# A change to a kernel

A Trainium2 kernel in Tile. Each change is traced through the code before it is run; then its result is given, and at the end why.

## The inputs

From the reference program:

~~~python
D_MODEL = 2048
BATCH = 1
SEQ = 256
DEPTH = 2
N_MIXERS = 2
N_S5_LAYERS = (DEPTH + N_MIXERS - 1) // N_MIXERS
N_ATTN_LAYERS = DEPTH // N_MIXERS
S5_GROUP = 16
S5_GROUPS = D_MODEL // S5_GROUP
S5_STATE = 64
S5_DIRS = 2
S5_DT_MIN = 1e-3
S5_DT_MAX = 1e-1
HEAD_DIM = 64
N_Q_HEADS = D_MODEL // HEAD_DIM
N_KV_HEADS = 4
GQA_GROUP = N_Q_HEADS // N_KV_HEADS
WINDOW = 128
BLOCK = 128
ROPE_THETA = 10000.0
D_FF = 4 * D_MODEL
NORM_EPS = 1e-6
NEG_INF = -1e30
kernel_name = "hybrid_s5_swa_sqrelu_encoder"
~~~

The reference program's inputs, by name, type and shape:

~~~text
x: float32 [1, 256, 2048]
positions: int32 [1, 256]
s5_norm: float32 [1, 2048]
s5_a_re: float32 [1, 2, 128, 64]
s5_a_im: float32 [1, 2, 128, 64]
s5_log_step: float32 [1, 2, 128]
s5_b_re: float32 [1, 2, 128, 64, 16]
s5_b_im: float32 [1, 2, 128, 64, 16]
s5_c_re: float32 [1, 2, 128, 16, 64]
s5_c_im: float32 [1, 2, 128, 16, 64]
s5_d: float32 [1, 2048]
s5_w_glu_a: float32 [1, 2048, 2048]
s5_w_glu_b: float32 [1, 2048, 2048]
attn_norm: float32 [1, 2048]
attn_w_qkv: float32 [1, 2048, 2560]
attn_q_gain: float32 [1, 64]
attn_k_gain: float32 [1, 64]
attn_sink: float32 [1, 32]
attn_w_o: float32 [1, 2048, 2048]
mlp_norm: float32 [2, 2048]
mlp_w_up: float32 [2, 2048, 8192]
mlp_w_down: float32 [2, 8192, 2048]
~~~

## The kernel

This version passes the check below. Parts that the changes do not touch are left out, as marked.

~~~python
import math
from contextlib import ExitStack
import numpy as np
import concourse.bass as bass
import concourse.tile as tile
from concourse import mybir
from concourse.masks import make_identity
F32 = mybir.dt.float32
F32R = mybir.dt.float32r
I32 = mybir.dt.int32
AF = mybir.ActivationFunctionType
ALU = mybir.AluOpType
AX = mybir.AxisListType
P = 128
D = 2048
L = 256
FF = 8192
G = 128
T = 4
NC = L // T
KT = D // P
EPS = 1e-6
KQ = ((1, 2, 3, 0), (0, 1, 2, 3))
NEG = -1e30
class Arena:
    def __init__(self, pool, bounds):
        self.pool, self.live = pool, {}
        self.slots = [[lo, hi, None, None] for lo, hi in zip(bounds, bounds[1:])]
    def get(self, name, shape, dtype=F32, top=False, at=None, lo=0):
        size = -(-int(np.prod(shape)) // 32) * 32
        kind = F32R if dtype == F32R else F32
        fits = []
        for s in self.slots:
            regs = sorted(r for r in self.live.values() if s[0] <= r[0] < s[1])
            if regs and s[2] != kind:
                continue
            end = max(s[0], lo)
            for a, b in regs + [(s[1], s[1])]:
                if at is not None:
                    if end <= at and at + size <= a:
                        fits.append((s, at))
                elif a - end >= size:
                    fits.append((s, a - size if top else end))
                end = max(end, b)
        assert fits and name not in self.live, (name, size, at, self.live)
        s, at = fits[-1 if top else 0]
        if s[2] != kind:
            tag = "slot%d" % s[0]
            s[2], s[3] = kind, self.pool.tile([P, s[1] - s[0]], kind, name=tag, tag=tag)
        self.live[name] = (at, at + size)
        at -= s[0]
        v = s[3][:, at:at + int(np.prod(shape))]
        if dtype != kind:
            v = v.bitcast(dtype)
        if len(shape) > 1:
            ax = "abcdef"[:len(shape)]
            v = v.rearrange("p (%s) -> p %s" % (" ".join(ax), " ".join(ax)), **dict(zip(ax, shape)))
        return v
    def free(self, *names):
        for n in names:
            for k in [k for k in self.live if k == n or k.startswith(n + "#")]:
                del self.live[k]
    def ring(self, name, n, shape, dtype=F32, at=None, lo=0):
        size = -(-int(np.prod(shape)) // 32) * 32
        return Ring([self.get("%s#%d" % (name, i), shape, dtype, at=None if at is None else at + i * size, lo=lo)
                     for i in range(n)])
class Ring:
    def __init__(self, tiles):
        self.tiles, self.i = tiles, -1
    def next(self):
        self.i = (self.i + 1) % len(self.tiles)
        return self.tiles[self.i]
class Scope:
    def __init__(self, ar, name, bufs, lo=0):
        self.ar, self.name, self.bufs, self.rings, self.lo = ar, name, bufs, {}, lo
    def reserve(self, name, n, dtype=F32, bufs=None):
        if name not in self.rings:
            self.rings[name] = self.ar.ring(self.name + "." + name, bufs or self.bufs, [n],
                                            F32R if dtype == F32R else F32, lo=self.lo)
    def tile(self, shape, dtype, name, bufs=None):
        n = int(np.prod(shape[1:]))
        self.reserve(name, n, dtype, bufs)
        t = self.rings[name].next()[:, :n]
        if dtype not in (F32, F32R):
            t = t.bitcast(dtype)
        if len(shape) > 2:
            ax = "abcdef"[:len(shape) - 1]
            t = t.rearrange("p (%s) -> p %s" % (" ".join(ax), " ".join(ax)), **dict(zip(ax, shape[1:])))
        return t
    def close(self):
        for n in self.rings:
            self.ar.free(self.name + "." + n)
def interleave(main, *others):
    others = [[g, r, 0.0] for g, r in others]
    for _ in main:
        for o in list(others):
            o[2] += o[1]
            while o[2] >= 1:
                o[2] -= 1
                if next(o[0], o) is o:
                    others.remove(o)
                    break
    for o in others:
        for _ in o[0]:
            pass
def later(g, n):
    for _ in range(n):
        yield
    yield from g
def drain(g):
    for _ in g:
        pass
class Kernel:
    def __init__(self, ctx, tc, d):
        self.ctx, self.tc, self.nc, self.d = ctx, tc, tc.nc, d
        nc = tc.nc
        self.const = ctx.enter_context(tc.tile_pool(name="const", bufs=1))
        self.ps = ctx.enter_context(tc.tile_pool(name="ps", bufs=8, space=bass.MemoryType.PSUM))
        self.dram = ctx.enter_context(tc.tile_pool(name="dram", bufs=8, space=bass.MemoryType.DRAM))
        self.small = ctx.enter_context(tc.tile_pool(name="small", bufs=2))
        self.ident = self.const.tile([P, P], F32, name="ident")
        make_identity(nc, self.ident)
        self.ones = self.const.tile([P, P], F32, name="ones")
        nc.vector.memset(self.ones, 1.0)
        self.ar = Arena(self.const, [0, 7168, 13312, 15360, 19456, 23552, 31744, 39936, 44032, 48128, 49664, 52224])
    def bank(self, shape=None):
        return self.ps.tile(shape or [P, 512], F32, name="bank")
    def rsqrt_steps(self, y, v, n):
        e = self.nc.vector
        hv = self.small.tile([P, n], F32, name="rs_h")
        t = self.small.tile([P, n], F32, name="rs_t")
        e.tensor_scalar(y.bitcast(I32), v.bitcast(I32), -0.5, 1597463007.0, op0=ALU.mult, op1=ALU.add)
        e.tensor_scalar_mul(hv, v, -0.5)
        for _ in range(3):
            if n == 1:
                e.scalar_tensor_tensor(t, y, y[:, 0:1], hv, op0=ALU.mult, op1=ALU.mult)
            else:
                e.tensor_mul(t, y, y)
                e.tensor_mul(t, t, hv)
            yield
            self.rs = e.scalar_tensor_tensor(y, t, 1.5, y, op0=ALU.add, op1=ALU.mult)
            yield
    def rsqrt(self, y, v, n):
        drain(self.rsqrt_steps(y, v, n))
    def exp_steps(self, out, x, n, pool):
        v = self.nc.vector
        k = pool.tile([P, n], F32, name="ex_k")
        r = pool.tile([P, n], F32, name="ex_r")
        e = pool.tile([P, n], I32, name="ex_e")
        xc = pool.tile([P, n], F32, name="ex_x")
        v.tensor_scalar(xc, x, -87.0, 88.0, op0=ALU.max, op1=ALU.min)
        yield
        v.tensor_scalar(k, xc, 1.4426950408889634, 12582912.0, op0=ALU.mult, op1=ALU.add)
        yield
        v.tensor_scalar_add(k, k, -12582912.0)
        yield
        v.scalar_tensor_tensor(r, k, -0.693359375, xc, op0=ALU.mult, op1=ALU.add)
        yield
        v.scalar_tensor_tensor(r, k, 2.12194440e-4, r, op0=ALU.mult, op1=ALU.add)
        yield
        v.tensor_scalar(e, k, 127.0, 8388608.0, op0=ALU.add, op1=ALU.mult)
        yield
        c = [1.0 / math.factorial(i) for i in range(9)]
        v.tensor_scalar(out, r, c[8], None, op0=ALU.mult)
        yield
        for i in range(7, 0, -1):
            v.scalar_tensor_tensor(out, out, c[i], r, op0=ALU.add, op1=ALU.mult)
            yield
        v.scalar_tensor_tensor(out, out, 1.0, e.bitcast(F32), op0=ALU.add, op1=ALU.mult)
        yield
    def sincos_steps(self, s, c, x, n, pool):
        nc, v = self.nc, self.nc.vector
        k = pool.tile([P, n], F32, name="sc_k")
        r = pool.tile([P, n], F32, name="sc_r")
        h = pool.tile([P, n], F32, name="sc_h")
        v.tensor_scalar(k, x, 1.0 / (2 * math.pi), 12582912.0, op0=ALU.mult, op1=ALU.add)
        yield
        v.tensor_scalar_add(k, k, -12582912.0)
        yield
        c1, c2 = 6.28125, 0.00193500518798828125
        c3 = 2 * math.pi - c1 - c2
        v.scalar_tensor_tensor(r, k, -c1, x, op0=ALU.mult, op1=ALU.add)
        yield
        v.scalar_tensor_tensor(r, k, -c2, r, op0=ALU.mult, op1=ALU.add)
        yield
        v.scalar_tensor_tensor(r, k, -c3, r, op0=ALU.mult, op1=ALU.add)
        yield
        v.tensor_scalar(r, r, -3.1415925, 3.1415925, op0=ALU.max, op1=ALU.min)
        yield
        nc.scalar.activation(s, r, AF.Sin)
        yield
        nc.scalar.activation(h, r, AF.Sin, scale=0.5)
        yield
        v.scalar_tensor_tensor(h, h, -2.0, h, op0=ALU.mult, op1=ALU.mult)
        yield
        v.tensor_scalar_add(c, h, 1.0)
        yield
    def sincos(self, *a):
        drain(self.sincos_steps(*a))
    def cmul(self, e, o, a, b, t):
        e.tensor_mul(t[0], a[0], b[0])
        e.tensor_mul(t[1], a[1], b[1])
        e.tensor_sub(o[0], t[0], t[1])
        e.tensor_mul(t[0], a[0], b[1])
        e.tensor_mul(t[1], a[1], b[0])
        e.tensor_add(o[1], t[0], t[1])
    def s5_setup(self):
        nc, d, ar = self.nc, self.d, self.ar
        v, g, a, pe = nc.vector, nc.gpsimd, nc.scalar, nc.tensor
        prm = ar.get("prm", [3, G], at=45568)
        nc.sync.dma_start(prm, d["prm"])
        xc = ar.get("xc", [2, 32, T, 16], at=0)
        for h in range(2):
            nc.sync.dma_start(xc[:, h], d["xc"][:, h])
        gn = ar.get("gn", [2, 512], at=13312)
        dd = ar.get("dd", [P], at=4096)
        nc.scalar.dma_start(dd, d["dd"])
        nc.scalar.dma_start(gn, d["gn"])
        self.msk = ar.get("msk", [16], at=48128)
        self.dcol = ar.get("dcol", [32], at=48160)
        nc.scalar.dma_start(self.msk, d["dmask"])
        nc.scalar.dma_start(self.dcol, d["dcol"])
# ... lines 223 to 230 left out
        rstd = self.small.tile([P, T], F32, name="rstd")
        def norm():
            ss = tp.tile([P, 2, T], F32, name="ss")
            for h in range(2):
                for t in range(T):
                    a.activation(sq[:, :32], xc[:, h, :, t, :], AF.Square, accum_out=ss[:, h, t:t + 1])
                yield
            sps = self.bank()
            for h in range(2):
                pe.matmul(sps[:, :T], lhsT=dd, rhs=ss[:, h], start=(h == 0), stop=(h == 1))
            ms = tp.tile([P, T], F32, name="ms")
# ... lines 242 to 246 left out
        def scale(h):
            for t in range(T):
                xb = xc[:, h, :, t, :].rearrange("p g (o c) -> p g o c", o=1).broadcast_to([P, 32, 2, 16])
                o = u2[h].rearrange("p g x (t c) -> p g x t c", t=T)[:, :, :, t, :]
                a.mul(o, xb, rstd[:, t:t + 1])
                yield
        def utrans(h):
            for i in range(0, 32, 4):
                yield
                b = self.bank()
                for j in range(4):
                    pe.transpose(b[:, j * P:(j + 1) * P], u2[h][:, i + j].rearrange("p x c -> p (x c)"), self.ident)
                a.copy(self.u[h][:, i:i + 4].rearrange("p g r c -> p (g r c)"), b)
        def u_scale():
            with self.tc.issue_after(self.evac.ins):
                drain(scale(1))
            ar.free("xc")
        def u_trans(h):
            drain(utrans(h))
            ar.free("u2%d" % h)
        def tables():
            are, aim, lst = prm[:, 0], prm[:, 1], prm[:, 2]
            step, mag, xr, xi, sn, cs = (tp.tile([P, G], F32, name=n) for n in ("step", "mag", "xr", "xi", "sn", "cs"))
            lam = self.lam = tb.tile([P, 2, 5, G], F32, name="lam")
            t2 = self.t2 = tb.tile([P, 2, 5, G], F32, name="t2")
# ... lines 272 to 281 left out
        def powers():
# ... lines 283 to 291 left out
            H = P // 2
# ... lines 293 to 302 left out
            a.copy(self.lsc[:, 2], lam[:, 1, 4])
        interleave(tables(), (later(norm(), 12), 0.5))
        drain(self.rsqrt_steps(rstd, self.ms, T))
        drain(scale(0))
# ... lines 307 to 309 left out
        def out_tables():
            H = P // 2
# ... lines 312 to 314 left out
            den, nr = (tp.tile([P, G], F32, name=n) for n in ("step", "mag"))
            f = tb.tile([P, 2, G], F32, name="f")
# ... lines 317 to 331 left out
            fl = tb.tile([P, 2, 5, G], F32, name="fl")
# ... lines 333 to 343 left out
        self.u_trans = u_trans
        return out_tables, u_scale, (tp, tb)
    def s5_a(self, h):
        nc, d = self.nc, self.d
        v, g, a, pe = nc.vector, nc.gpsimd, nc.scalar, nc.tensor
        H = P // 2
        e = v if h == 0 else g
        u, tab = self.u[h], self.tab
        def statein(b, pin):
            for i in range(0, 8, 4):
                bk = self.bank()
                for j in range(4):
                    gl = b * 8 + i + j
# ... lines 357 to 363 left out
                self.evac = a.copy(o, bk.rearrange("p (r g k) -> p r g k", r=2, g=4))
        prev = None
        for b in range(8):
            g0 = h * 64 + b * 8
            bc = self.r_bca.next()
            nc.sync.dma_start(bc, d["bca"][h * 8 + b])
            bs = self.r_bs.next()
            e.tensor_add(bs, bc[:, 0], bc[:, 1])
            q = self.r_q.next()
            for k, src in ((0, bc[:, 1]), (1, bs), (2, bc[:, 0])):
                tb = tab[:, k, :, g0:g0 + 8].rearrange("p t (g o) -> p g t o", o=1).broadcast_to([P, 8, T, 16])
                sb = src.rearrange("p g (o c) -> p g o c", o=1).broadcast_to([P, 8, T, 16])
                e.tensor_mul(q[:, :, k], tb, sb)
                yield
            pin = self.r_pin.next()
            for i in range(0, 8, 2):
                bk = self.bank()
                for j in range(2):
                    qf = q[:, i + j].rearrange("p k t c -> p (k t c)")
# ... lines 383 to 389 left out
                yield
            if prev is not None:
                if b == 1:
                    self.u_trans(h)
# ... lines 394 to 399 left out
    def s5_lambda(self):
        self.lb = self.bank()[:, :384].rearrange("p (k g) -> p k g", k=3)
        self.nc.scalar.copy(self.lb, self.lsc)
    def s5_scan(self, h, after=None):
        v = self.nc.vector
        st, y = self.st[h], self.y[h]
        lb = self.lb[:, :, h * 64:(h + 1) * 64]
        lr, li = lb[:, 0:1].broadcast_to([P, 2, 64]), lb[:, 1:3]
        x = self.bank()[:, :128].rearrange("p (r g) -> p r g", r=2)
        for k in range(1, NC):
            with self.tc.issue_after(after.ins) if after and k == 1 else ExitStack():
# ... lines 411 to 415 left out
    def s5_expand_steps(self, e, h, b, at):
        nc, d = self.nc, self.d
        g0 = h * 64 + b * 8
        bc = (self.r_bcv if e is nc.vector else self.r_bc).next()
        nc.sync.dma_start(bc, d["cp"][h * 8 + b])
        E = self.ex[h, b] = self.ar.get("E%d%d" % (h, b), [8, 10, 16], at=at)
# ... lines 422 to 430 left out
    def s5_expand(self, *a):
        drain(self.s5_expand_steps(*a))
    def s5_kern(self, h, b):
        nc, d = self.nc, self.d
        g = nc.gpsimd
        u = h * 8 + b
        bp = self.r_bp.next()
        nc.sync.dma_start(bp, d["bp"][u])
        E = self.ex[h, b]
        bk = self.bank()
        for j in range(8):
            q, c = j % 4, j // 4 * 160
            nc.tensor.matmul(bk[q * 32:(q + 1) * 32, c:c + 160], lhsT=bp[:, j],
                             rhs=E[:, j].rearrange("p s c -> p (s c)"), start=True, stop=True)
        md = self.r_md.next()
        mb = self.msk.rearrange("p (o c) -> p o c", o=1).broadcast_to([P, 2, 16])
        db = self.dcol[:, u * 2:u * 2 + 2].rearrange("p (g o) -> p g o", o=1).broadcast_to([P, 2, 16])
        g.tensor_mul(md, mb, db)
        kk = self.r_kk.next()
        nc.scalar.copy(kk[:, :, 48:208], bk[:, :320].rearrange("p (g c) -> p g c", g=2))
        if (h, b // 2) not in self.scr:
            self.scr[h, b // 2] = self.dram.tile([32, 4, 2, 512], F32, name="scr")
        scr = self.scr[h, b // 2]
        def finish():
            g.tensor_add(kk[:, :, 48:64], kk[:, :, 48:64], md)
            for q in range(4):
                nc.sync.dma_start(scr[:, q, b % 2], kk[q * 32:(q + 1) * 32].rearrange("p g c -> p (g c)"))
        return finish
    def s5_gather(self, h, m, at):
        tp = self.tp[h, m] = self.ar.get("tp%d%d" % (h, m), [16, 64], at=at)
        scr = self.scr[h, m].rearrange("p q x (s c) -> p (q x s) c", c=256)
        for dr in range(2):
            for s in range(T):
                w = (3 - s if dr == 0 else 12 - s) * 16
                self.nc.sync.dma_start(tp[dr * 64 + s * 16:dr * 64 + s * 16 + 16], scr[dr * 16:dr * 16 + 16, :, w:w + 64])
    def s5_kk(self, *ats):
        r = Ring([self.ar.get("kk#%d" % at, [2, 256], at=at) for at in ats])
        for kk in r.tiles:
            self.nc.gpsimd.memset(kk[:, :, 0:48], 0.0)
            self.nc.gpsimd.memset(kk[:, :, 208:256], 0.0)
        return r
    def s5_shift(self, h, b, eng):
        a = self.nc.scalar
        H = P // 2
        so = self.so[h, b] = self.r_so.next()
        sv = self.st[h][:, :, :, b * 8:(b + 1) * 8].rearrange("p k r g -> p g r k")
        for ri, cp in ((0, a.copy), (1, eng)):
            s = slice(ri * H, (ri + 1) * H)
            cp(so[s, :, 0, 1:NC], sv[0:H, :, ri, 0:NC - 1])
            cp(so[s, :, 1, 0:NC - 1], sv[H:P, :, ri, 0:NC - 1][:, :, ::-1])
    def s5_out(self, h, b):
        pe = self.nc.tensor
        H = P // 2
        u, E, tp, so = self.u[h], self.ex[h, b], self.tp[h, b // 2], self.so[h, b]
        if b % 2 == 0:
            self.ybk = self.bank()
        for j in range(0, 8, 2):
            for n in range(3):
# ... lines 489 to 500 left out
        if b % 2 == 1:
            self.ar.free("tp%d%d" % (h, b // 2))
            z = self.zt[h, b // 2] = self.r_z.next()
            self.nc.scalar.activation(z.rearrange("p t (g c) -> p g t c", g=8),
                                      self.ybk.rearrange("p (g t c) -> p g t c", g=8, t=T), AF.Gelu_apprx_tanh)
    def s5_ztrans(self, h, kq):
        z = self.zt[h, kq]
        bk = self.bank()
        for t in range(T):
            self.nc.tensor.transpose(bk[:, t * P:(t + 1) * P], z[:, t], self.ident)
        bv = bk.rearrange("p (t r c) -> p r t c", t=T, r=2)
        o = [self.z[h][:, kq, :, i].rearrange("p r (t c) -> p r t c", t=T) for i in range(2)]
        self.nc.scalar.copy(o[0], bv)
        self.nc.vector.tensor_sub(o[1], bv, o[0].bitcast(F32))
    def wload(self):
        if self.wsrc:
            src = self.wsrc.pop(0)
            if src is None:
                self.wring(D)
                src = self.wsrc.pop(0)
            raw, hi, lo = (r.next() for r in self.wr)
            self.nc.sync.dma_start(raw, src)
            self.nc.scalar.copy(hi, raw)
            e = self.nc.gpsimd if len(self.wsrc) in self.wpool else self.nc.vector
            e.tensor_sub(lo, raw, hi.bitcast(F32))
            self.wq.append((hi, lo))
    def wring(self, n):
        ar = self.ar
        ar.free("wraw", "whi", "wlo")
        at = ((9216, 10240), (13312, 14336, 15360), (16384, 17408, 18432)) if n < D else \
            ((19456, 21504), (7168, 9216, 11264), (13312, 15360, 17408))
        self.wr = [Ring([ar.get("%s#%d" % (m, o), [n], dt, at=o) for o in a])
                   for m, dt, a in zip(("wraw", "whi", "wlo"), (F32, F32R, F32R), at)]
    def wnext(self, ahead=1):
        while len(self.wq) < 1 + ahead and self.wsrc and not (self.wq and self.wsrc[0] is None):
            self.wload()
        return self.wq.pop(0)
    def mm3(self, out, xh, xl, wh, wl, first, last):
        pe = self.nc.tensor
        pe.matmul(out, lhsT=xh, rhs=wh, start=first, stop=False)
        pe.matmul(out, lhsT=xl, rhs=wh, start=False, stop=False)
        pe.matmul(out, lhsT=xh, rhs=wl, start=False, stop=last)
    def norm_begin(self, n):
        self.gain_src = self.d["gains"][n]
        self.act = self.ar.get("act", [KT, 2, L], F32R, at=23552)
        self.ss = self.small.tile([P, 2, 4], F32, name="ss")
    def norm_gain(self, cb):
        gain = self.tmp.tile([P, 512], F32, name="gain")
        self.nc.sync.dma_start(gain, self.gain_src[:, cb * 512:(cb + 1) * 512])
        return gain
    def norm_pre(self, cb, tt, gain, hg):
        nc = self.nc
        r = self.resid[:, tt, cb * 512:(cb + 1) * 512]
        nc.gpsimd.tensor_mul(hg, r, gain)
        sq = self.tmp.tile([P, 512], F32, name="sq")
        nc.scalar.activation(sq, r, AF.Square, accum_out=self.ss[:, tt, cb:cb + 1])
    def norm_post(self, cb, tt, hg):
        nc = self.nc
        bk = self.bank()
        for j in range(4):
            nc.tensor.transpose(bk[:, j * P:(j + 1) * P], hg[:, j * P:(j + 1) * P], self.ident)
        o = self.act[:, cb * 4:(cb + 1) * 4, :, tt * P:(tt + 1) * P]
        bv = bk.rearrange("p (k c) -> p k c", k=4)
        nc.scalar.copy(o[:, :, 0], bv)
        nc.vector.tensor_sub(o[:, :, 1], bv, o[:, :, 0].bitcast(F32))
    def norm_end(self, tt):
        nc = self.nc
        if tt == 0:
            self.rstd = self.small.tile([P, 2], F32, name="rstd")
        ms = self.small.tile([P, 1], F32, name="ms")
        nc.vector.reduce_sum(ms, self.ss[:, tt, :], axis=AX.X)
        nc.vector.tensor_scalar(ms, ms, 1.0 / D, EPS, op0=ALU.mult, op1=ALU.add)
        self.rsqrt(self.rstd[:, tt:tt + 1], ms, 1)
    def rstd_row(self, rb):
        nc = self.nc
        bk = self.bank()
        for tt in range(2):
            dg = self.small.tile([P, P], F32, name="dg")
            nc.vector.tensor_scalar_mul(dg, self.ident, self.rstd[:, tt:tt + 1])
            nc.tensor.matmul(bk[:, tt * P:(tt + 1) * P], lhsT=self.ones, rhs=dg, start=True, stop=True)
        nc.vector.tensor_copy(rb, bk[:, :L])
    def zk(self, kt):
        return self.z[kt // 8][:, KQ[kt // 8][(kt % 8) // 2], kt % 2]
    def glu_mm(self, bk, kts):
        n = 1
        for i, kt in enumerate(kts):
            if i % n == 0:
                wh, wl = self.wnext()
                n = wh.shape[1] // 1024
                wh, wl = (w.rearrange("p (n x c) -> p n x c", n=n, x=2) for w in (wh, wl))
            for tt in range(2):
                xh, xl = (self.zk(kt)[:, j, tt * P:(tt + 1) * P] for j in range(2))
                for x in range(2):
                    self.mm3(bk[tt][x], xh, xl, wh[:, i % n, x], wl[:, i % n, x], kt == kts[0], kt == kts[-1])
            yield
    def glu_banks(self):
        return [[self.bank() for _ in range(2)] for _ in range(2)]
    def glu_early(self):
        self.part = {}
        for cb in (1, 2, 3, 0):
# ... lines 601 to 607 left out
            else:
                self.bk0 = bk
                mm = self.glu_mm(bk, range(KT))
                for _ in range(8):
                    next(mm)
                    yield
                self.mm0 = mm
    def glu_post(self, cb, bk):
# ... lines 616 to 619 left out
        for tt in range(2):
# ... lines 621 to 626 left out
            sg = self.tmp.tile([P, 512], F32, name="sq")
            nc.scalar.activation(sg, yb, AF.Sigmoid)
            y = self.tmp.tile([P, 512], F32, name="hg")
# ... lines 630 to 637 left out
    def glu_rest(self):
        post = None
        for cb in range(4):
            bk = self.glu_banks() if cb else self.bk0
            mm = self.glu_mm(bk, range(8, KT)) if cb else self.mm0
            if post is None:
                drain(mm)
            else:
                next(mm)
                interleave(mm, (post, 0.7))
            post = self.glu_post(cb, bk)
        return post
    def mlp(self, nxt, fin):
        nc, ar = self.nc, self.ar
        pe = nc.tensor
        last = nxt is None
        pool = Scope(ar, "ml", 2, 48128)
        rb = pool.tile([P, L], F32, name="rb", bufs=1)
        hTs = [ar.get("hT#%d" % i, [n, L], at=o) for i, (n, o) in enumerate(((32, 31744), (16, 39936), (16, 44032)))]
        def hT(kt):
            return hTs[0][:, kt] if kt < 32 else hTs[kt // 16 - 1][:, kt % 16]
        act = self.act
        def up_mm(bk, wh, wl, kts):
            for kt in kts:
                pe.matmul(bk, lhsT=wh[:, kt], rhs=act[:, kt].rearrange("p x c -> p (x c)"), start=(kt == 0), stop=False)
                pe.matmul(bk[:, :L], lhsT=wl[:, kt], rhs=act[:, kt, 0], start=False, stop=(kt == KT - 1))
        def up_post(fb, bk):
            t = pool.tile([P, L], F32, name="up_t")
            nc.scalar.copy(t, bk[:, L:])
            s = pool.tile([P, L], F32, name="up_s")
            nc.vector.tensor_add(s, bk[:, :L], t)
            nc.vector.scalar_tensor_tensor(s, s, 0.0, rb, op0=ALU.max, op1=ALU.mult)
            nc.scalar.activation(hT(fb), s, AF.Square)
        def wup():
            return (w.rearrange("p (k c) -> p k c", k=KT) for w in self.wnext())
        early = []
        next(fin)
        next(fin)
        for fb in range(2):
            wh, wl = wup()
            bk = self.bank()
            up_mm(bk, wh, wl, range(12))
            early.append((bk, wh, wl))
            next(fin)
        drain(fin)
        for tt in range(2):
            self.norm_end(tt)
        for fb in range(2):
            up_mm(*early[fb], range(12, KT))
        self.rstd_row(rb)
        for fb in range(2):
            up_post(fb, early[fb][0])
        post = None
        for fb in range(2, FF // P):
            wh, wl = wup()
            bk = self.bank()
            up_mm(bk, wh, wl, range(KT))
            if post:
                up_post(*post)
            post = (fb, bk)
        NK = FF // P
        def split(kt):
            hh = pool.tile([P, L], F32R, name="hh", bufs=3)
            hl = pool.tile([P, L], F32R, name="hl", bufs=3)
            nc.scalar.copy(hh, hT(kt))
            nc.vector.tensor_sub(hl, hT(kt), hh.bitcast(F32))
            return hh, hl
        def down(kt, tt, hh, hl, wh, wl):
            ts = slice(tt * P, (tt + 1) * P)
            for x, w in ((hh, wh), (hl, wh), (hh, wl)):
                for cb in range(4):
                    pe.matmul(bks[tt][cb], lhsT=x[:, ts], rhs=w[:, cb * 512:(cb + 1) * 512],
                              start=(kt == 0 and w is wh and x is hh), stop=(kt == NK - 1 and w is wl))
# ... lines 711 to 713 left out
        ar.free("act")
        bks = [[self.bank() for _ in range(4)] for _ in range(2)]
        pend = []
        for kt in range(NK):
# ... lines 718 to 730 left out
        def end(tt):
            for cb in range(4):
                cs = slice(cb * 512, (cb + 1) * 512)
                gain = None if last else self.norm_gain(cb)
                nc.vector.tensor_add(self.resid[:, tt, cs], self.resid[:, tt, cs], bks[tt][cb])
                if last:
                    nc.sync.dma_start(self.d["out"][:, tt, cs], self.resid[:, tt, cs])
                else:
                    self.norm_pre(cb, tt, gain, hx[:, tt, cb])
            if not last:
                self.norm_end(tt)
        def post(tt):
            for cb in range(4):
                self.norm_post(cb, tt, hx[:, tt, cb])
                yield
# ... lines 746 to 752 left out
        if not last:
            drain(post(0))
            return post(1)
    def attn(self, fin):
        pool = Scope(self.ar, "at", 2, 39936)
        fin = self.attn_(pool, fin)
        pool.close()
        self.ar.free("aT")
        return fin
    def attn_setup(self, pool):
        nc, d, v = self.nc, self.d, self.nc.vector
        pos = pool.tile([P, 2], I32, name="pos", bufs=1)
        fr = pool.tile([P, 32], F32, name="fr", bufs=1)
        gq = pool.tile([P, 2, 64], F32, name="gq", bufs=1)
        self.bias = pool.tile([P, 2, L], F32, name="bias", bufs=1)
        self.sink = pool.tile([P, 32], F32, name="sink", bufs=1)
        for t, n in ((pos, "pos"), (fr, "freq"), (gq, "qkg"), (self.bias, "band"), (self.sink, "sink")):
            nc.gpsimd.dma_start(t, d[n])
        pf = pool.tile([P, 2], F32, name="pf", bufs=1)
        v.tensor_copy(pf, pos)
        self.ropeA = pool.tile([P, 2, 2, 64], F32, name="ropeA", bufs=1)
        self.ropeB = pool.tile([P, 2, 2, 64], F32, name="ropeB", bufs=1)
        ang = pool.tile([P, 2, 32], F32, name="ang", bufs=1)
        sn = pool.tile([P, 64], F32, name="sn", bufs=1)
        cs = pool.tile([P, 64], F32, name="cs", bufs=1)
# ... lines 778 to 787 left out
    def rope(self, pool, src, n, x, tt):
        v = self.nc.vector
        t1 = pool.tile([P, n, 2, 32], F32, name="rp_a") if n == 8 else self.tmp.tile([P, n, 2, 32], F32, name="gain")
        t2 = pool.tile([P, n, 2, 32], F32, name="rp_b", bufs=1) if n == 8 else self.tmp.tile([P, n, 2, 32], F32, name="sq")
        sv = src.rearrange("p (n s c) -> p n s c", n=n, s=2)
        A = self.ropeA[:, x, tt].rearrange("p (o s c) -> p o s c", o=1, s=2).broadcast_to([P, n, 2, 32])
        B = self.ropeB[:, x, tt].rearrange("p (o s c) -> p o s c", o=1, s=2).broadcast_to([P, n, 2, 32])
        v.tensor_mul(t1, sv, A)
        v.tensor_mul(t2, sv[:, :, ::-1], B)
        self.nc.gpsimd.tensor_add(t1, t1, t2)
        return t1.rearrange("p n s c -> p (n s c)")
    def head_r(self, pool, src, n, tt, scale, name):
        nc, v = self.nc, self.nc.vector
        sq = self.tmp.tile([P, 512], F32, name="sq")
        nc.scalar.activation(sq[:, :n * 64], src, AF.Square, scale=self.rstd[:, tt:tt + 1])
        ms = self.small.tile([P, n], F32, name="hms")
        v.reduce_sum(ms, sq[:, :n * 64].rearrange("p (n c) -> p n c", n=n), axis=AX.X)
        v.tensor_scalar(ms, ms, 1.0 / 64, EPS, op0=ALU.mult, op1=ALU.add)
        r = pool.tile([P, n], F32, name=name)
        self.rsqrt(r, ms, n)
        v.tensor_scalar(r, r, self.rstd[:, tt:tt + 1], scale, op0=ALU.mult, op1=ALU.mult)
        return r
    def attn_head(self, pool, g, banks):
        nc, v, a, pe = self.nc, self.nc.vector, self.nc.scalar, self.nc.tensor
        kT, vt = self.kT, self.vt
        qs = []
        for tt in range(2):
            r8 = self.head_r(pool, banks[tt], 8, tt, 0.125, "r8")
            qs.append((r8, self.rope(pool, banks[tt], 8, 0, tt)))
            yield
        for tt in range(2):
            r8, qr = qs[tt]
            bk = self.bank()
            for j in range(4):
                pe.transpose(bk[:, j * P:(j + 1) * P], qr[:, j * P:(j + 1) * P], self.ident)
            qT = pool.tile([P, 4, P], F32, name="qT")
            a.copy(qT.rearrange("p h c -> p (h c)"), bk)
            yield
            sm = pool.tile([P, 8, L], F32, name="sm")
            mx = self.small.tile([P, 8], F32, name="mx")
            for hq in range(2):
                bks = [self.bank() for _ in range(2)]
                for i in range(2):
                    for j in range(2):
# ... lines 832 to 840 left out
            nm = self.small.tile([P, 8], F32, name="nm")
            es = self.small.tile([P, 8], F32, name="es")
            den = self.small.tile([P, 8], F32, name="den")
# ... lines 844 to 853 left out
            v.reciprocal(den, den)
            ob = self.bank()
            for hp in range(4):
                bk = self.bank()
                for j in range(2):
                    h = 2 * hp + j
# ... lines 860 to 862 left out
                pT = pool.tile([P, 2, 2, P], F32, name="pT")
                a.copy(pT.rearrange("p a b c -> p (a b c)"), bk)
                for j in range(2):
                    for kt in range(2):
                        pe.matmul(ob[j * 64:(j + 1) * 64, hp * P:(hp + 1) * P], lhsT=vt[:, kt, g * 64:(g + 1) * 64],
                                  rhs=pT[:, j, kt], start=(kt == 0), stop=(kt == 1))
                yield
            o = self.aT[:, g * 4:(g + 1) * 4, :, tt * P:(tt + 1) * P]
            ov = ob.rearrange("p (h c) -> p h c", h=4)
            a.copy(o[:, :, 0], ov)
            v.tensor_sub(o[:, :, 1], ov, o[:, :, 0].bitcast(F32))
            yield
    def proj(self, x, bk, kts, k0, kn):
        for kg in kts:
            wh, wl = (w.rearrange("p (k c) -> p k c", k=4) for w in self.wnext())
            for k in range(4):
                self.proj_tile(x, bk, kg, wh, wl, (0, 1), k0, kn, (k,))
                yield
    def proj_tile(self, x, bk, kg, wh, wl, tts, k0, kn, ks=range(4)):
        for k in ks:
            kt = kg * 4 + k
            for tt in tts:
                xh, xl = (x[:, kt, i, tt * P:(tt + 1) * P] for i in range(2))
                self.mm3(bk[tt], xh, xl, wh[:, k], wl[:, k], kt == k0, kt == kn)
    def attn_(self, pool, fin):
        nc, v, a, pe = self.nc, self.nc.vector, self.nc.scalar, self.nc.tensor
        pool.reserve("sm", 8 * L)
        self.attn_setup(pool)
        self.kT = pool.tile([P, 4, L], F32, name="kT", bufs=1)
        self.vt = pool.tile([P, 2, L], F32, name="vt", bufs=1)
        bk = [self.bank() for _ in range(2)]
        kw = []
        for kg in range(3):
            wh, wl = (w.rearrange("p (k c) -> p k c", k=4) for w in self.wnext(1 if kg < 2 else 0))
            kw.append((wh, wl))
            self.proj_tile(self.act, bk, kg, wh, wl, (0,), 0, KT - 1)
            if kg < 2:
                next(fin)
                next(fin)
        drain(fin)
        self.ar.free("hx")
        self.aT = self.ar.get("aT", [KT, 2, L], F32R, at=31744)
        for kg in range(3):
            self.proj_tile(self.act, bk, kg, *kw[kg], (1,), 0, KT - 1)
            if kg == 0:
                self.wload()
        drain(self.proj(self.act, bk, (3,), 0, KT - 1))
        kr = []
        for tt in range(2):
            kb = bk[tt][:, :L]
            r = self.head_r(pool, kb, 4, tt, 1.0, "rk")
            kn = self.tmp.tile([P, 4, 64], F32, name="hg")
            v.tensor_mul(kn, kb.rearrange("p (n c) -> p n c", n=4), r.rearrange("p (n o) -> p n o", o=1).broadcast_to([P, 4, 64]))
            a.mul(self.vt[:, tt], bk[tt][:, L:], self.rstd[:, tt:tt + 1])
            k4 = self.rope(pool, kn.rearrange("p n c -> p (n c)"), 4, 1, tt)
            kd = pool.tile([P, 4, 2, 64], F32, name="pT")
            for i in range(2):
                nc.gpsimd.tensor_copy(kd[:, :, i], k4.rearrange("p (n c) -> p n c", n=4))
            kr.append(kd)
        def keys():
            for tt in range(2):
                b = self.bank()
                for j in range(4):
                    pe.transpose(b[:, j * P:(j + 1) * P], kr[tt][:, j].rearrange("p a c -> p (a c)"), self.ident)
                a.copy(self.kT[:, :, tt * P:(tt + 1) * P], b.rearrange("p (g c) -> p g c", g=4))
                yield
        prev = keys()
        for g in range(4):
            bk = [self.bank() for _ in range(2)]
            interleave(self.proj(self.act, bk, range(4), 0, KT - 1), (prev, 1.4))
            prev = self.attn_head(pool, g, bk)
        ob = {cb: [self.bank() for _ in range(2)] for cb in range(2)}
        def wo_early():
            for cb in range(2):
                yield from self.proj(self.aT, ob[cb], range(3), 0, KT - 1)
        interleave(wo_early(), (prev, 1.0))
        self.ar.free("act")
        self.norm_begin(2)
        def fin(cb):
            gain = self.norm_gain(cb)
            hg = []
            for tt in range(2):
                cs = slice(cb * 512, (cb + 1) * 512)
                v.tensor_add(self.resid[:, tt, cs], self.resid[:, tt, cs], ob[cb][tt])
                hg.append(self.tmp.tile([P, 512], F32, name="hg"))
                self.norm_pre(cb, tt, gain, hg[tt])
                yield
            for tt in range(2):
                self.norm_post(cb, tt, hg[tt])
                yield
        def fins(*cbs):
            for cb in cbs:
                yield from fin(cb)
        for cb in range(2):
            drain(self.proj(self.aT, ob[cb], (3,), 0, KT - 1))
        for cb in range(2, 4):
            ob[cb] = [self.bank() for _ in range(2)]
            interleave(self.proj(self.aT, ob[cb], range(4), 0, KT - 1), (fins(0, 1) if cb == 2 else fins(2), 0.6))
        return fins(3)
    def run(self):
        nc, d, ar = self.nc, self.d, self.ar
        self.wq, self.wpool = [], ()
        self.wsrc = ([d["wge"][c, k] for c in (1, 2, 3, 0) for k in range(KT // 2)] + [None] + [d["wgl"][c, k] for c in range(4) for k in range(KT // 4)]
                     + [d["wup"][0, b] for b in range(64)] + [d["wdn"][0, b] for b in range(64)]
                     + [d["wqkv"][c, k] for c in range(5) for k in range(4)]
                     + [d["wo"][c, k] for c in range(2) for k in range(3)] + [d["wo"][c, 3] for c in range(2)]
                     + [d["wo"][c, k] for c in range(2, 4) for k in range(4)]
                     + [d["wup"][1, b] for b in range(64)] + [d["wdn"][1, b] for b in range(64)])
        v, g = nc.vector, nc.gpsimd
        v, g = nc.vector, nc.gpsimd
        out_tables, u_scale, tmps = self.s5_setup()
        self.ex, self.tp, self.so, self.zt, self.scr = {}, {}, {}, {}, {}
        self.r_md = ar.ring("md", 2, [2, 16], at=48192)
        self.r_q = ar.ring("q", 2, [8, 3, T, 16], at=4096)
        self.r_pin = ar.ring("pin", 2, [8, 2, P], at=7168)
        self.r_bca = ar.ring("bca", 2, [2, 8, 16], at=11264)
        self.r_bs = ar.ring("bs", 2, [8, 16], at=11776)
        self.r_bc = ar.ring("bc", 1, [2, 8, 2, 16], at=12032)
        self.wt = [ar.get("wt#0", [8, 5, 16], at=12544), ar.get("wt#1", [8, 5, 16], at=48960)]
        self.st = []
        self.y = [ar.get("y#%d" % h, [2, 64], at=48704 + 128 * h) for h in range(2)]
        self.s5_lambda()
        interleave(self.s5_a(0), (out_tables(), 0.2))
        u_scale()
        for t in tmps:
            t.close()
        ar.free("prm")
        self.r_bcv = ar.ring("bcv", 1, [2, 8, 2, 16], at=45568)
        self.r_bp = Ring([ar.get("bp#%d" % at, [8, 32], at=at) for at in (15104, 47872)])
        self.r_kk = self.s5_kk(14592, 47360)
        self.s5_expand(g, 0, 1, 13312)
        def fills(*units):
            for b, at in units:
                yield from self.s5_expand_steps(v, 0, b, at)
        interleave(self.s5_scan(0), (fills((0, 17920), (6, 15360), (7, 16640), (5, 2560)), 0.3))
        last = self.scanned
        def pool():
            for b, at in ((2, 46080), (3, 0), (4, 1280)):
                yield from self.s5_expand_steps(g, 0, b, at)
        def kerns():
            for b in (0, 1, 6, 7, 2, 5, 3):
                finish = self.s5_kern(0, b)
                yield
                finish()
        interleave(self.s5_a(1), (pool(), 0.14), (later(kerns(), 2), 0.11))
        ar.free("bca", "bs", "q", "pin", "tab", "bcv", "wt#0")
        self.s5_kern(0, 4)()
        for m in (1, 2, 3, 0):
            self.s5_gather(0, m, 7168 + 1024 * m)
        ar.free("kk", "bp", "bc")
        self.r_bc = ar.ring("bc", 1, [2, 8, 2, 16], at=12544)
        self.r_bp = ar.ring("bp", 1, [8, 32], at=13056)
        self.r_kk = self.s5_kk(6656)
        self.s5_expand(g, 1, 7, 11264)
        self.s5_kern(1, 7)()
        scan = self.s5_scan(1, last)
        def sc(n):
            for _ in range(n):
                next(scan, None)
        self.r_so = ar.ring("so", 2, [8, 2, NC], at=4096)
        self.r_z = ar.ring("zt", 1, [T, P], at=6144)
        for so in self.r_so.tiles:
            g.memset(so[:, :, 0, 0:1], 0.0)
            g.memset(so[:, :, 1, NC - 1:NC], 0.0)
        prev = None
        for i, b in enumerate((2, 3, 4, 5, 6, 7, 0, 1)):
            self.s5_shift(0, b, v.tensor_copy)
            self.s5_out(0, b)
            sc(2)
            if i == 1:
                self.z = [ar.get("z0", [4, 2, 2, L], F32R, at=44032)]
                self.s5_expand(g, 1, 6, 0)
            elif i == 3:
                self.s5_expand(g, 1, 5, 1280)
                self.s5_expand(g, 1, 4, 2560)
            if i % 2:
                prev = b // 2
            elif prev is not None:
                self.s5_ztrans(0, prev)
        self.s5_ztrans(0, prev)
        ar.free("st0", "u0")
        self.r_kk.tiles += self.s5_kk(39168).tiles
        for b, at in ((3, 37888), (0, 39936), (1, 41216), (2, 42496)):
            self.s5_expand(g, 1, b, at)
        self.wring(D // 2)
        ge = self.glu_early()
        def glu(n, m=2):
            for _ in range(n):
                next(ge, None)
                sc(m)
        def kern(b):
            finish = self.s5_kern(1, b)
            glu(1)
            finish()
# ... lines 1057 to 1089 left out
        fin = self.attn(fin)
        self.mlp(None, fin)
H2 = P // 2
DD = np.ascontiguousarray(np.tile(np.eye(H2, dtype=np.float32), (2, 2)))
DMASK = np.tile(np.concatenate([np.eye(16, dtype=np.float32), np.zeros((16, 16), np.float32)]), (4, 1))
GPERM = (np.arange(2)[:, None, None] * 64 + np.arange(2)[None, None, :] * 32 + np.arange(32)[None, :, None]).reshape(-1)
def lay_s5(x, s5_norm, s5_a_re, s5_a_im, s5_log_step, s5_b_re, s5_b_im, s5_c_re, s5_c_im, s5_d, **_):
    c = np.ascontiguousarray
    def gp(t):
        return t[:, GPERM].transpose(0, 2, 1).reshape(P, G)
    lst = np.broadcast_to(s5_log_step[0][:, :, None], (2, G, H2))
    prm = np.stack([gp(s5_a_re[0]), gp(s5_a_im[0]), gp(lst)], axis=1)
    B = [t[0][:, GPERM] for t in (s5_b_re, s5_b_im)]
    C = [t[0][:, GPERM] for t in (s5_c_re, s5_c_im)]
# ... lines 1104 to 1110 left out
    xc = x[0].reshape(64, 4, 2, 2, 32, 16).transpose(3, 0, 2, 4, 1, 5).reshape(P, 2, 32, 4, 16)
    return {"prm": c(prm), "bca": c(bca), "cp": c(cp.reshape(16, P, 2, 8, 2, 16)), "bp": c(bp.reshape(16, P, 8, 32)), "gn": c(gn), "dcol": c(dcol), "xc": c(xc),
            "dmask": DMASK, "dd": DD}
def lay_dense(x, positions, s5_w_glu_a, s5_w_glu_b, attn_norm, attn_w_qkv, attn_q_gain, attn_k_gain,
# ... lines 1115 to 1122 left out
    r["sink"] = c(np.broadcast_to(attn_sink[0], (P, 32)))
    r["gains"] = c(np.broadcast_to(np.stack([mlp_norm[0], attn_norm[0], mlp_norm[1]])[:, None], (3, P, D)))
    def blocks(w, k):
        w = w.reshape(KT // k, k, P, -1, 512).transpose(3, 0, 2, 1, 4)
        return w
    ga, gb = blocks(s5_w_glu_a[0], 1), blocks(s5_w_glu_b[0], 1)
    kord = [h * 8 + q * 4 + kq for h in range(2) for kq in KQ[h] for q in range(2)]
    w = np.stack([ga, gb], axis=4).reshape(4, KT, P, D // 2)[:, kord]
    r["wge"] = c(w[:, :KT // 2])
    r["wgl"] = c(w[:, KT // 2:].reshape(4, KT // 4, 2, P, D // 2).transpose(0, 1, 3, 2, 4)).reshape(4, KT // 4, P, D)
    qkv = np.concatenate([attn_w_qkv[0][:, D:], attn_w_qkv[0][:, :D]], axis=1)
    r["wqkv"] = c(blocks(qkv, 4)).reshape(5, 4, P, D)
    r["wo"] = c(blocks(attn_w_o[0], 4)).reshape(4, 4, P, D)
    r["wup"] = c(mlp_w_up.reshape(2, KT, P, FF // P, P).transpose(0, 3, 2, 1, 4)).reshape(2, FF // P, P, D)
    r["wdn"] = c(mlp_w_down).reshape(2, FF // P, P, D)
    return r
TOK = 4 * (np.arange(L) % NC) + np.arange(L) // NC
FREQ = (np.float32(10000.0) ** (-np.arange(32, dtype=np.float32) * np.float32(2.0) / np.float32(64))).astype(np.float32)
BAND = np.ascontiguousarray(
    np.where(np.abs(TOK[:, None] - TOK[None, :]) <= 128, 0.0, NEG).astype(np.float32).reshape(2, P, L).transpose(1, 0, 2))
def kernel(**inputs):
    import concourse.bacc as bacc
# ... lines 1145 to 1148 left out
    d = {k: nc.dram_tensor("in_" + k, t.shape, mybir.dt.from_np(t.dtype), kind="ExternalInput").ap()
         for k, t in arrays.items()}
    d["out"] = nc.dram_tensor("out", (P, 2, D), F32, kind="ExternalOutput").ap()
    with tile.TileContext(nc, schedule_with_timeline_sim=True) as tc, ExitStack() as ctx:
        Kernel(ctx, tc, d).run()
    r = run_bass_kernel_spmd(nc, [{"in_" + k: t for k, t in arrays.items()}], core_ids=[0])
    o = np.asarray(r.results[0]["out"]).transpose(1, 0, 2).reshape(L, D)
    y = np.empty((1, L, D), np.float32)
    y[0, TOK] = o
    return y
~~~

## The check

Each version is built for the chip and then run in the instruction-level simulator with its race detector on. The run must end, and the outputs must be finite and agree with the reference within bounds. A version can fail by a data race, a semaphore race, a deadlock, NaN or inf, wrong values, a read of memory that it has not written, or a refusal by the build. The simulator fills memory that was never written with NaN and refuses most reads of bytes that still belong to an earlier tile. Tile gives a tile its slot at its first write; tiles of one tag take their slots in the order in which the code first writes them, while other ready work may be reordered; a deadlock over slots is found when the kernel is built.

## Change 1, to the kernel above

~~~diff
--- before.py
+++ after.py
@@ -115,7 +115,9 @@
         self.ctx, self.tc, self.nc, self.d = ctx, tc, tc.nc, d
         nc = tc.nc
         self.const = ctx.enter_context(tc.tile_pool(name="const", bufs=1))
-        self.ps = ctx.enter_context(tc.tile_pool(name="ps", bufs=8, space=bass.MemoryType.PSUM))
+        self.ps = ctx.enter_context(tc.tile_pool(name="ps", bufs=1, space=bass.MemoryType.PSUM))
+        self.banks = [self.ps.tile([P, 512], F32, name="bank%d" % i, tag="bank%d" % i) for i in range(8)]
+        self.psum = Ring(self.banks)
         self.dram = ctx.enter_context(tc.tile_pool(name="dram", bufs=8, space=bass.MemoryType.DRAM))
         self.small = ctx.enter_context(tc.tile_pool(name="small", bufs=2))
         self.ident = self.const.tile([P, P], F32, name="ident")
@@ -123,8 +125,8 @@
         self.ones = self.const.tile([P, P], F32, name="ones")
         nc.vector.memset(self.ones, 1.0)
         self.ar = Arena(self.const, [0, 7168, 13312, 15360, 19456, 23552, 31744, 39936, 44032, 48128, 49664, 52224])
-    def bank(self, shape=None):
-        return self.ps.tile(shape or [P, 512], F32, name="bank")
+    def bank(self):
+        return self.psum.next()
     def rsqrt_steps(self, y, v, n):
         e = self.nc.vector
         hv = self.small.tile([P, n], F32, name="rs_h")
@@ -957,7 +959,7 @@
             drain(self.proj(self.aT, ob[cb], (3,), 0, KT - 1))
         for cb in range(2, 4):
             ob[cb] = [self.bank() for _ in range(2)]
-            interleave(self.proj(self.aT, ob[cb], range(4), 0, KT - 1), (fins(0, 1) if cb == 2 else fins(2), 0.6))
+            interleave(self.proj(self.aT, ob[cb], range(4), 0, KT - 1), (fins(0, 1) if cb == 2 else fins(2), 0.15))
         return fins(3)
     def run(self):
         nc, d, ar = self.nc, self.d, self.ar
~~~

### Trace

1. The hunks, in order:
 - Pool `ps` goes from `bufs=8` with the shared tag `bank` to `bufs=1` with eight tags `bank0`..`bank7`. Each tag is one `[P, 512]` F32 tile (2 KiB), held in `self.banks` and cycled by `self.psum`.
 - `bank()` drops its shape argument and returns `self.psum.next()`.
 - In `attn_`, the `fins` rate goes from 0.6 to 0.15.

2. Space and names. 8 × 2 KiB = 16 KiB per partition, which is all of PSUM and the same total as before. Every printed `bank(...)` call passes no argument, so the signature change is harmless where visible. `Ring` is defined above `Kernel` and starts at `i = -1`, so the first call gives `bank0`. This closes without a fault.

3. Could the permanent tiles deadlock? No tile shares a tag with another, so no tile waits for a slot release. Reuse becomes ordinary read and write dependencies on the same tile, traced in program order. No slot cycle arises from the ring. Those dependencies also order reuse across engines, so neither a race nor a bank collision follows from it.

4. What does the ring guarantee about lifetime? Before, each call made a new tile that kept its slot until its last access. Now call n and call n+8 return the same tile object. A value that stays live across eight later calls is overwritten, and legally so as far as the tracking is concerned. Each long-lived holder therefore needs a call count.

5. Holder one is `self.lb`. `s5_lambda` does `self.lb = self.bank()[:, :384]` and `nc.scalar.copy(self.lb, self.lsc)`. Call its bank k. Next comes `interleave(self.s5_a(0), ...)`.
 - Trip b=0: `for i in range(0, 8, 2): bk = self.bank()` takes k+1..k+4.
 - Trip b=1: four more, k+5..k+8, so the fourth is bank k again. Also `self.u_trans(h)` runs, and `utrans` takes eight banks, one per `i` in `range(0, 32, 4)`.
 - By b=7 the per-trip loop alone has made 32 calls. `statein` adds two per block it serves.
 Bank k has thus been rewritten several times before the scan. The number of calls in the omitted part of `out_tables` cannot be told, but extra calls cannot restore lambda.

6. Is lambda written again before it is read? `s5_scan(0)` takes `lb = self.lb[:, :, h * 64:(h + 1) * 64]`, then `lr` and `li` from it. The only printed write of `self.lb` is in `s5_lambda`, called once before `s5_a(0)`. The scan's body is partly left out, but `lr, li` are built from this view for its recurrence over `range(1, NC)`, 63 steps. The multiplier is then whatever PE output last filled bank k. That is a fault in every schedule.

7. Would that be a refused read? The bank is one tile, so no bytes belong to an earlier tile, and columns 0..383 were written by the lambda copy itself. The bytes are defined, so the read is accepted and the coefficient is wrong.

8. Holder two is `s5_scan(1, last)`. It is a generator stepped by `sc(2)` between `s5_out`, `s5_ztrans` and `s5_kern` calls, each taking banks. Its `lb` is overwritten while the scan is partway, and `scan` in turn writes into a bank that an open GLU group holds. This is a second corruption of the same kind.

9. Holder three is the GLU. `glu_early` keeps `self.bk0` (four banks) open past its eight early steps. For cb=1, `glu_rest` takes four more. Other bank calls between `glu` steps also advance the ring into open groups. On a chip, a foreign `start=True` there replaces the partial sums. The Trainium skill's PSUM page says such a mistake shows as wrong numbers and raises no error.

10. The attention tail: `ob[0]` and `ob[1]` hold four banks while `wo_early` is interleaved with `attn_head`. That head calls `bank()` six or more times per `tt`, so it wraps onto `ob`. The rate 0.15 only defers the later steps of `fins` to the drain in `interleave`. At cb=2, `fins(0, 1)` takes four norm banks, right after the two of `ob[2]`. It adds no order fault of its own.

11. Could the bad coefficient overflow? With a large enough replacement, 63 multiplications could reach inf, and then NaN. The input magnitudes and the exact last writer of bank k are in omitted lines, so this remains possible and unproven.

12. Ranking: the overwritten lambda comes first and is certain, followed by the interleaved scan and the open accumulation groups. The lambda accesses are tracked and defined. The forecast is a run that ends with values far from the reference. Overflow to NaN is the main alternative.

Verdict before the run: it gives wrong values (chance of passing: 3 in 100).

### Result

The version produced NaN or inf.

~~~text
NonfiniteError: bank2_63 has 2 nonfinite elements, 0.01220703125%
~~~

## Why change 1 failed

Another version passed the same check. Against the failing version:

~~~diff
--- before.py
+++ after.py
@@ -115,9 +115,7 @@
         self.ctx, self.tc, self.nc, self.d = ctx, tc, tc.nc, d
         nc = tc.nc
         self.const = ctx.enter_context(tc.tile_pool(name="const", bufs=1))
-        self.ps = ctx.enter_context(tc.tile_pool(name="ps", bufs=1, space=bass.MemoryType.PSUM))
-        self.banks = [self.ps.tile([P, 512], F32, name="bank%d" % i, tag="bank%d" % i) for i in range(8)]
-        self.psum = Ring(self.banks)
+        self.ps = ctx.enter_context(tc.tile_pool(name="ps", bufs=8, space=bass.MemoryType.PSUM))
         self.dram = ctx.enter_context(tc.tile_pool(name="dram", bufs=8, space=bass.MemoryType.DRAM))
         self.small = ctx.enter_context(tc.tile_pool(name="small", bufs=2))
         self.ident = self.const.tile([P, P], F32, name="ident")
@@ -126,7 +124,7 @@
         nc.vector.memset(self.ones, 1.0)
         self.ar = Arena(self.const, [0, 7168, 13312, 15360, 19456, 23552, 31744, 39936, 44032, 48128, 49664, 52224])
     def bank(self):
-        return self.psum.next()
+        return self.ps.tile([P, 512], F32, name="bank")
     def rsqrt_steps(self, y, v, n):
         e = self.nc.vector
         hv = self.small.tile([P, n], F32, name="rs_h")
~~~

`bank()` returned one of eight permanent tiles in turn, so a held result was lawfully overwritten eight calls later. `s5_lambda` stores the lambda coefficients in `self.lb` once. Then `s5_a(0)` makes 4 × 8 calls in its pair loop, and `utrans` adds 8. `s5_scan(0)` next multiplies its state by whatever lies in that bank, for `range(1, NC)`, 63 steps. The multiplying lines are left out, but `lr` and `li` are views of that bank. From a value near 1, a factor above about 4.1 per step passes the fp32 maximum within 63 steps.

The message fits: 2 elements at 0.01220703125% means 16384 elements, or 128 × 128, the size of `x = self.bank()[:, :128]`. A 128-column transpose has that size too, so the scan state is likely, not proved. If `statein` runs eight times and no omitted line takes a bank, `sps` is `bank0`, lambda `bank1`, 56 calls follow, and `x` is `bank2`, the named tile.

The deciding rule comes from the code and Tile's tile tracking: accesses to one tile are ordered, but its contents are not preserved. The repair restores `bufs=8` and `self.ps.tile([P, 512], F32, name="bank")`, whose slot is kept until the last access. That cures the fault. A chip would get the same corrupted coefficients, since the overwrite is in the ordered program (not run).

The trace in hindsight. Steps 5 and 6 found the cause; the wrong turn is in step 12. Step 11 rightly called overflow "possible and unproven", but step 12 put finite wrong values first without weighing what the check meets on the way. The printed `for k in range(1, NC)` already gave 63 repeated multiplications, so a modest factor of about 4.1 suffices, and a nonfinite intermediate ends the run before any output is compared. The magnitudes themselves are not printed.

Step 10's "six or more" is true but loose: the printed lines of `attn_head` call `bank()` ten times per `tt` (1 + 4 + 1 + 4), which alone exceeds the ring. Step 9 leaves the cause of loss vague, as `glu_early` is partly left out.

The further faults of steps 8 to 10, lambda overwritten during the interleaved scan and open accumulation banks, are absent from the passing version, where each held tile keeps its own slot.

To carry over. When a pool of released tiles becomes a fixed ring of permanent ones, count the ring calls between each long-held tile's write and its last read. If the lost value is a multiplier in a long recurrence, rank overflow on the way above finite wrong outputs.
